# A change to a kernel

A Trainium2 kernel in raw Bass. Each change is traced through the code before it is run; then its result is given, and at the end why.

## The inputs

From the reference program:

~~~python
D_MODEL = 1024
BATCH = 1
SEQ = 256
DEPTH = 2
DEC_BATCH = 8
DEC_SEQ = 4
PAST_LEN = 2048
PAGE_SIZE = 128
N_BRANCH = 4
BRANCH_WIDTH = D_MODEL // N_BRANCH
EPS = 1e-6
GLA_HEADS = 4
GLA_HEAD_K = BRANCH_WIDTH // GLA_HEADS // 2
GLA_HEAD_V = BRANCH_WIDTH // GLA_HEADS
GLA_GATE_RANK = 16
GLA_GATE_TAU = 16.0
GLA_CHUNK = 32
MLA_HEADS = 4
MLA_NOPE_DIM = 64
MLA_ROPE_DIM = 32
MLA_V_DIM = BRANCH_WIDTH // MLA_HEADS
MLA_Q_LORA = 256
MLA_KV_LORA = 128
ROPE_THETA = 10000.0
Q_BLOCK = 128
RWKV_HEADS = 4
RWKV_HEAD = BRANCH_WIDTH // RWKV_HEADS
RWKV_DECAY_LORA = 64
RWKV_A_LORA = 64
RWKV_GATE_LORA = 128
RWKV_LN_EPS = 64e-5
MLSTM_HEADS = 4
MLSTM_HEAD_QK = BRANCH_WIDTH // MLSTM_HEADS
MLSTM_HEAD_V = BRANCH_WIDTH // MLSTM_HEADS
MLSTM_CHUNK = 64
MEM_LEN = 256
CA_HEADS = 4
CA_HEAD_DIM = D_MODEL // CA_HEADS
D_FF = 2816
CONV_W = 3
GLA_SIZES = (GLA_HEADS * GLA_HEAD_K, GLA_HEADS * GLA_HEAD_K, GLA_HEADS * GLA_HEAD_V, GLA_GATE_RANK, GLA_HEADS * GLA_HEAD_V)
~~~

The reference program's inputs, by name, type and shape:

~~~text
x_prompt: float32 [1, 256, 1024]
x_sample: float32 [8, 4, 1024]
mem_prompt: float32 [1, 256, 1024]
cache_ckv: float32 [2, 160, 128, 128]
cache_kpe: float32 [2, 160, 128, 32]
page_table: int32 [8, 16]
cache_mem_k: float32 [2, 8, 256, 4, 256]
cache_mem_v: float32 [2, 8, 256, 4, 256]
state_gla: float32 [2, 8, 4, 32, 64]
state_rwkv: float32 [2, 8, 4, 64, 64]
state_rwkv_shift: float32 [2, 8, 1024]
state_mlstm_c: float32 [2, 8, 4, 64, 64]
state_mlstm_n: float32 [2, 8, 4, 64]
state_mlstm_m: float32 [2, 8, 4]
state_conv: float32 [2, 8, 2, 2816]
norm_pre_mix: float32 [2, 1024]
norm_post_mix: float32 [2, 1024]
norm_pre_ca: float32 [2, 1024]
norm_post_ca: float32 [2, 1024]
norm_pre_ffn: float32 [2, 1024]
norm_post_ffn: float32 [2, 1024]
w_in: float32 [2, 1024, 7352]
gla_w_gate2: float32 [2, 16, 128]
gla_b_gate: float32 [2, 128]
gla_norm: float32 [2, 64]
mla_norm_q: float32 [2, 256]
mla_norm_kv: float32 [2, 128]
mla_w_uq: float32 [2, 256, 384]
mla_w_uk: float32 [2, 4, 128, 64]
mla_w_uv: float32 [2, 4, 128, 64]
rwkv_mu: float32 [2, 1024]
rwkv_w0: float32 [2, 256]
rwkv_w2: float32 [2, 64, 256]
rwkv_a0: float32 [2, 256]
rwkv_a2: float32 [2, 64, 256]
rwkv_g2: float32 [2, 128, 256]
rwkv_k_k: float32 [2, 256]
rwkv_k_a: float32 [2, 256]
rwkv_r_k: float32 [2, 4, 64]
rwkv_ln_w: float32 [2, 256]
rwkv_ln_b: float32 [2, 256]
mlstm_i_bias: float32 [2, 4]
mlstm_f_bias: float32 [2, 4]
mlstm_norm: float32 [2, 256]
w_branch: float32 [2, 4, 256, 1024]
w_out: float32 [2, 1024, 1024]
ca_norm_mem: float32 [2, 1024]
ca_w_q: float32 [2, 1024, 1024]
ca_w_k: float32 [2, 1024, 1024]
ca_w_v: float32 [2, 1024, 1024]
ca_w_o: float32 [2, 1024, 1024]
ffn_w_up: float32 [2, 1024, 5632]
ffn_conv_w: float32 [2, 3, 2816]
ffn_conv_b: float32 [2, 2816]
ffn_w_down: float32 [2, 2816, 1024]
~~~

## The kernel

This version passes the check below. Parts that the changes do not touch are left out, as marked.

~~~python
from contextlib import ExitStack
import numpy as np
import concourse.bass as bass
from concourse import mybir
F32 = mybir.dt.float32
I32 = mybir.dt.int32
ALU = mybir.AluOpType
ACT = mybir.ActivationFunctionType
AX = mybir.AxisListType
P = 128
D = 1024
KD = D // P
L = 2
TP, NB, TS = 256, 8, 4
NS = NB * TS
N = TP + NS
PAGES, PAGE = 16, 128
KV_SLOTS = 7
POOL = NB * PAGES * 5 // 4
KEYS = PAGES * PAGE
FF = 2816
KF = FF // P
MEM = 256
CH = 64
NCH = TP // CH
TT = [(0, 128), (128, 128), (256, NS)]
EXT = 1 + TP + NB * (1 + TS)
# ... lines 28 to 30 left out
SCALE_MLA = 96.0 ** -0.5
SCALE_CA = 256.0 ** -0.5
GQ, GK, GR, CQ, CKV, MIX1, MIX2, MQ, MK, MO, RW = 0, 1, 2, 4, 6, 7, 8, 9, 11, 13, 15
NF = 23
I_AT, GLO_AT, KR_AT, KRS_AT = 0, 32, 64, 96
_v, VEC = 0, {}
for _name, _n in (("pre_mix", 8), ("post_mix", 8), ("pre_ca", 8), ("post_ca", 8), ("pre_ffn", 8), ("post_ffn", 8),
                  ("mem", 8), ("mu", 8), ("w0", 2), ("a0", 2), ("k_k", 2), ("k_a", 2), ("r_k", 2), ("ln_w", 2),
                  ("ln_b", 2), ("ml_norm", 2), ("gla_norm", 1), ("gla_b", 1), ("norm_q", 2), ("norm_kv", 1),
                  ("conv_w", 3 * KF), ("conv_b", KF), ("i_bias", 1), ("f_bias", 1)):
    VEC[_name] = _v
    _v += _n
NVEC = _v
_v, MAT = 0, {}
for _name, _n in (("gate2", 128), ("uq", 2 * 512), ("uk", 2 * 128), ("uv", 4 * 64), ("wa", 256), ("g2", 256)):
    MAT[_name] = _v
# ... lines 47 to 59 stand in the diff
GEMM_BANKS = 4
EARLY = 3
# ... lines 62 to 64 left out
MIXING += [(stage, d, n) for d in range(2, KD) for n in range(4) for stage in ("gate", "up")]
FFN = [("ffn_a", 0)]
# ... lines 67 to 72 stand in the diff
        nonlocal at
# ... lines 74 to 81 stand in the diff
    for stage, d, n in MIXING:
        add(stage, (d, n), *((KD, "act") if stage == "gate" else (2, "dve")))
# ... lines 84 to 97 left out
LOG_EXP, SILU, SIGMOID, GELU = "natural_log_exp_and_others", "silu_and_others", "sigmoid_and_others", "gelu_and_others"
MEM_SQUARES_AT, MEM_SUMS_AT = (2, 3), (3, 3)
TILES, NBLOCK = plan()
NSLOT = -(-NBLOCK // SLOT)
READER = [t[4] for t in TILES]
READ_NO = [READER[:g].count(READER[g]) + 1 for g in range(len(TILES))]
def tiles_of(*stages):
    return [(g, t) for g, t in enumerate(TILES) if t[0] in stages]
# ... lines 106 to 109 left out
    return READ_NO[next(g for g, t in tiles_of("gate") if t[1] == (d, n))]
def slot_done(s):
    end = min((s + 1) * SLOT, NBLOCK)
# ... lines 113 to 124 stand in the diff
    "gla_tensor": ("gla_z", "gla_turned", "gla_att", "gla_ds", "gla_o", "gla_ss"),
    "gla_scalar": ("gla_log", "gla_exp", "gla_sq", "gla_r"),
# ... lines 127 to 137 left out
}
SERIES = {stage: series for series, stages in STAGES.items() for stage in stages}
# ... lines 140 to 145 stand in the diff
            return ctx.enter_context(nc.sbuf_tensor(name, shape, dt))
        sems = {}
        def S(name):
            name = SERIES.get(name, name)
# ... lines 150 to 161 stand in the diff
        O = sb("o_branches", [P, KD, N])
        SQ = sb("squares", [P, KD, N])
        PR = sb("projected", [P, RW, N])
        RE = sb("rwkv_projected", [P, 8, EXT])
        VT = sb("values_by_token", [P, 3, 512])
        RS = sb("rstd", [P, N])[:, :]
        r_hs = sb("rwkv_last_rows", [P, 8, NB])
# ... lines 169 to 171 left out
        ps = ctx.enter_context(nc.psum_tensor("banks", [P, 8, 512], F32))
# ... lines 173 to 180 left out
            return a, word + n
        def C(name, n=None, rows=P, r0=0):
# ... lines 183 to 189 stand in the diff
        eps, eps_r, one = C("eps"), C("eps_r"), C("one")
        kv, w0 = [], 0
# ... lines 192 to 214 left out
        g_st, w0 = carve(w0, NCH + 1, 64)
        g_ra, w0 = carve(w0, 2, N)
        g_s0, w0 = carve(w0, NB, 64)
        g_s1, _ = carve(g0, NB, 64)
# ... lines 219 to 223 left out
        m_kt, _ = carve(g0, 4, 512)
        m_ck, w0 = carve(w0, N)
        m_cktok, w0 = carve(w0, 3, P)
        m_kp, w0 = carve(w0, N)
# ... lines 228 to 235 left out
        m_pt, _ = carve(g0, 2, 4, P)
# ... lines 237 to 259 left out
        l_mo, w0 = carve(w0, 1 + NB)
        l_m0, w0 = carve(w0, NB)
# ... lines 262 to 267 left out
        l_c0, w0 = carve(w0, 2, NB * 64)
        l_n0, w0 = carve(w0, 2, NB)
# ... lines 270 to 275 left out
        l_cp, w0 = carve(w0, 2, 64)
        l_np, w0 = carve(w0, 2)
# ... lines 278 to 306 left out
        r_st, w0 = carve(w0, 2, 64)
        r_s0, w0 = carve(w0, 2, NB * 64)
        r_ub = prf[:, 0:2048].rearrange("p (h n) -> p h n", h=4)
        r_vb = prf[:, 2048:4096].rearrange("p (h n) -> p h n", h=4)
        r_sh, w0 = carve(w0, 8, 1 + NB)
# ... lines 312 to 320 left out
        RW_TOKENS = ((6, 7), (6, 7), (0, 0))
# ... lines 322 to 326 left out
        c_mkt, w0 = carve(w0, KD, MEM)
        c_mv, w0 = carve(w0, 2, D)
# ... lines 329 to 345 left out
        f_s, w0 = carve(w0, KF, 2 * NB)
        f_o, w0 = carve(w0, KF, 2 * (1 + NB))
# ... lines 348 to 359 left out
        def read_done(eng, stage):
            g = tiles_of(stage)[-1][0]
            eng.wait_ge(*at("bank_read_" + READER[g], READ_NO[g]))
        class Steps:
            def __init__(self, eng, chain):
                self.eng, self.chain, self.n = eng, chain, {}
# ... lines 366 to 422 stand in the diff
                                for p in range(PAGES)]
# ... lines 424 to 434 stand in the diff
                        slot(s)
                    for i in range(KV_LENT):
                        sp.wait_ge(*at("gemm_done", slot_done(LENT + lent_slots(i)[1] - RING)))
                        cache(own + i)
                    for b in range(KV_SLOTS, NB):
                        cache(b)
                    for s in range(LENT, NSLOT):
# ... lines 442 to 497 stand in the diff
                    def put(out, lhs, rhs):
                        return mm(out, lhs, rhs, start=True, stop=True, skip_group_check=True)
# ... lines 500 to 503 left out
                    def fence(ins):
                        fences[0] += 1
                        ins.then_inc(S("rows_free"), 1)
                        pe.wait_ge(*at("rows_free", fences[0]))
# ... lines 508 to 510 left out
                    def gemm(g, rhs, lhs=None, width=N, normed=None):
                        stage, _, first, n, _ = TILES[g]
                        if g >= GEMM_BANKS:
                            h = g - GEMM_BANKS
                            pe.wait_ge(*at("bank_read_" + READER[h], READ_NO[h]))
                        bank = g % GEMM_BANKS
                        if lhs is None:
                            for k in range(n):
                                slot_here(first + k)
                                if normed:
                                    pe.wait_ge(*at(normed + "_done", k + 1))
                                last = mm(ps[:, bank, 0:width], block_of(first + k), rhs(k), start=k == 0, stop=k == n - 1)
                        else:
                            for k in range(n // 4):
                                slot_here(first + 4 * k)
                                i = first + 4 * k
                                four = ring[:, i // SLOT % RING, i % SLOT * P:(i % SLOT + 4) * P]
                                a = lhs(k)
                                last = mm(ps[0:a.shape[1], bank, :], a, four, start=k == 0, stop=k == n // 4 - 1)
                        last.then_inc(S("gemm_done"), 1)
                    def slot_here(i):
                        s = i // SLOT
                        if s >= arrived[0]:
                            pe.wait_ge(*at(f"slot_full{s % RING}", 16 * (s // RING + 1)))
                            arrived[0] = s + 1
                    def sum_squares(name, ks=range(KD), sq=SQ):
                        for k in ks:
                            pe.wait_ge(*at(name + "_sq", k + 1))
                            last = mm(ps[:, 7, 0:sq.shape[2]], C("ones"), sq[:, k, :], start=k == 0, stop=k == KD - 1)
                            if k == KD - 1:
                                last.then_inc(S(name + "_ss"), 1)
                    def projection(stage, rhs, norm):
# ... lines 543 to 545 left out
                        mm(ps[:, 7, 0:N], C("ones"), SQ[:, 0, :], start=True, stop=False)
                        pe.wait_ge(*at(norm + "_sq", KD))
# ... lines 548 to 554 stand in the diff
                                slot_here(t[2] + k)
                                last = mm(ps[:, g % GEMM_BANKS, 0:N], block_of(t[2] + k), H[:, k, :], start=k == 0, stop=k == KD - 1)
                                if k == KD - 1:
                                    last.then_inc(S("gemm_done"), 1)
# ... lines 559 to 567 stand in the diff
                    for g, t in tiles_of("in_tok"):
                        c0, n = TT[t[1]]
# ... lines 570 to 986 left out
                    for g, t in tiles_of("mem_k"):
# ... lines 988 to 1024 left out
                    def mem_scores(g):
                        for b in (2 * g, 2 * g + 1):
# ... lines 1027 to 1032 left out
                            last.then_inc(S("ca_ss_s"), 1)
                    def mem_turns(g):
                        pe.wait_ge(*at("ca_pn_s", g + 1))
# ... lines 1036 to 1039 left out
                        last.then_inc(S("ca_pt_s"), 1)
# ... lines 1041 to 1045 left out
                    for b in range(NB):
                        i = NB + b
                        pe.wait_ge(*at("ca_pts", b // 2 + 1))
# ... lines 1049 to 1055 left out
                        last.then_inc(S("ca_o_s"), 1)
# ... lines 1057 to 1059 left out
                    last.then_inc(S("ca_ot"), 1)
# ... lines 1061 to 1063 left out
                    for g, t in tiles_of("ffn_a", "ffn_g")[EARLY:]:
                        gemm(g, lambda k: H[:, k, :], normed="pre_ffn" if t[:2] == ("ffn_a", 2) else None)
# ... lines 1066 to 1075 stand in the diff
                        step(A(out, in_, ACT.Copy), signal)
                    def wait(name, n=1):
                        act.wait_ge(*at(name, n))
                    def tile_ready(g):
                        wait("gemm_done", g + 1)
                    def rms(name, rs=RS):
                        wait(name + "_ss")
                        step(A(rs, ps[:, 7, 0:rs.shape[1]], ACT.Ln, bias=eps, scale=1.0 / D))
                        step(A(rs, rs, ACT.Exp, scale=-0.5), name + "_rstd")
                    def squares(name, src, gained, sq=SQ, after=None):
# ... lines 1086 to 1091 stand in the diff
                            else:
                                step(A(gained[:, k, :], src[:, k, :], ACT.Identity, scale=V(name, k)), name + "_gained")
                                step(A(sq[:, k, :], src[:, k, :], ACT.Square), name + "_sq")
                    def into(stage, dst, name=None):
                        for g, t in tiles_of(stage):
# ... lines 1097 to 1099 left out
                            src = ps[:, g % GEMM_BANKS, 0:N]
                            if name:
                                step(A(SQ[:, t[1], :], src, ACT.Square), name + "_sq")
# ... lines 1103 to 1113 stand in the diff
                            if j == RW:
                                wait("halo")
# ... lines 1116 to 1127 left out
                    for g, t in tiles_of("in_tok"):
                        if t[1] == 1:
                            wait("gla_cum")
                            step(A(g_eb, g_cum, ACT.Exp, scale=1.0 / 16))
                            step(A(g_enb, g_cum, ACT.Exp, scale=-1.0 / 16))
                            step(A(g_ebe, g_t2, ACT.Exp, scale=1.0 / 16), "gla_exp")
# ... lines 1134 to 1139 stand in the diff
                    wait("gla_ss")
                    step(A(g_ra, ps[:, 0:2, 0:N], ACT.Ln, bias=eps, scale=1.0 / 64))
# ... lines 1142 to 1148 left out
                    for qt in range(2):
                        nk = (qt + 1) * P
                        wait("mla_max", qt + 1)
                        for h in range(4):
                            c = h % 2 * 256
                            step(A(m_p[qt][:, h, 0:nk], ps[:, 2 * qt + h // 2, c:c + nk], ACT.Exp, bias=m_nm[qt][:, h:h + 1],
                                   scale=SCALE_MLA, accum_out=m_sum[qt][:, h:h + 1]), "mla_p" if h == 3 else None)
                    for qt in range(2):
                        wait("mla_pt", qt + 1)
# ... lines 1158 to 1160 left out
                        wait("mla_ol", qt + 1)
                        copy(m_ol[:, :, qt * P:(qt + 1) * P], ps[:, 6, :].rearrange("p (h t) -> p h t", h=4), "mla_olc")
                    def exps(g):
                        wait("mla_nm", g + 1)
# ... lines 1165 to 1170 left out
                    for b in range(NB):
# ... lines 1172 to 1174 left out
                        for j in range(5):
                            n = 5 * b + j
                            wait("pages_turned", n + 1)
                            if b:
                                wait("page_scores", b)
# ... lines 1180 to 1222 left out
                    def rw_tokens(i):
                        n = TT[i][1]
                        for k, j in enumerate(RW_TOKENS[i]):
                            wait("rw_tok", 2 * i + k + 1)
                            copy(r_tok[i][0:n, 2 * k:2 * k + 2, :], ps[0:n, j, :].rearrange("p (a b) -> p a b", a=2), "rw_tokc")
                    def rw_level(level):
                        j, i = RW_LEVELS[level]
                        n = TT[i][1]
                        wait("rw_x", level + 1)
                        copy(r_x[i][0:n, :, 0:n], ps[0:n, RW_BANKS[i][0], 0:4 * n].rearrange("p (h s) -> p h s", h=4), "rw_xc")
                    def rw_bv_gt(i):
                        n, (bv, gt) = TT[i][1], RW_BG[i]
                        wait("rw_bg", i + 1)
# ... lines 1236 to 1243 left out
                    for c in range(NCH):
                        s = slice(64 * (c % 2), 64 * (c % 2) + 64)
                        wait("rw_u", c + 1)
# ... lines 1247 to 1250 left out
                    wait("rw_u", 5)
# ... lines 1252 to 1254 left out
                    wait("rw_ds", 5)
# ... lines 1256 to 1260 left out
                    step(A(r_s, r_s, ACT.Exp, scale=-0.5), "rw_r")
                    tables(SIGMOID)
# ... lines 1263 to 1269 stand in the diff
                            wait("load_mem", 16)
                            squares("mem", c_mem, c_mem, c_mkt)
# ... lines 1272 to 1276 left out
                    for g, t in tiles_of("mem_k"):
# ... lines 1278 to 1292 left out
                    for qt in range(2):
                        wait("ca_max", qt + 1)
                        for h in range(4):
                            c, k = h % 2 * MEM, 4 * qt + h
                            step(A(c_p[qt][:, h, :], ps[:, 2 * qt + h // 2, c:c + MEM], ACT.Exp, bias=c_nm[:, k:k + 1],
                                   scale=SCALE_CA, accum_out=c_sum[:, k:k + 1]), "ca_p" if h == 3 else None)
                    for qt in range(2):
                        wait("ca_pt", qt + 1)
                        copy(c_pt, ps[:, 4:6, :].rearrange("p b (h t) -> p b h t", h=4), "ca_ptc")
                        wait("ca_o", qt + 1)
                        copy(H[:, :, qt * P:(qt + 1) * P].rearrange("p (a d) t -> p a d t", a=2),
                             ps[:, 6:8, :].rearrange("p a (d t) -> p a d t", d=4), "ca_oc")
                    for g in range(NB // 2):
                        wait("ca_max_s", g + 1)
                        for b in (2 * g, 2 * g + 1):
                            step(A(c_ps[:, b, :], ps[:, g, b % 2 * MEM:(b % 2 + 1) * MEM], ACT.Exp, bias=c_nm[:, b:b + 1],
                                   scale=SCALE_CA, accum_out=c_sum[:, b:b + 1]), "ca_p_s" if b % 2 else None)
                    wait("ca_o_s", NB)
                    copy(c_po, ps[:, 0, 0:256], "ca_po")
                    wait("ca_ot")
# ... lines 1313 to 1319 left out
                    wait("conv_halo", 2)
                    a_tiles = tiles_of("ffn_a")
                    for k in range(KF + 1):
                        if k < KF:
                            g, t = a_tiles[k]
                            if k >= 2:
                                tile_ready(g)
                                wait("conv_state", k - 1)
# ... lines 1328 to 1330 left out
                        if k >= 1:
                            wait("conv", k)
                            step(A(f_c[:, (k - 1) % 2, :], f_c[:, (k - 1) % 2, :], ACT.Gelu), "gelu")
# ... lines 1334 to 1346 stand in the diff
                    def tt(out, a, b, op, signal=None):
                        step(v.tensor_tensor(out, a, b, op), signal)
# ... lines 1349 to 1357 left out
                    def fill(out, value, signal=None):
                        step(v.memset(out, value), signal)
                    MUL, ADD, SUB, MAX, MIN = ALU.mult, ALU.add, ALU.subtract, ALU.max, ALU.min
                    def normed(name, dst, rs=RS):
# ... lines 1362 to 1364 left out
                    def scaled_late(name, tiles):
                        wait(name + "_rstd")
                        for k in range(KD):
                            if k < KD - 1:
                                wait(name + "_early", k + 1)
                            else:
                                wait("gemm_done", tiles[-1][0] + 1)
                            tt(H[:, k, :], H[:, k, :], RS, MUL, name + "_done")
                    def residual(name):
                        for k in range(1, KD - 1):
                            wait(name + "_sq", k + 1)
                            tt(SQ[:, 0, :], SQ[:, 0, :], SQ[:, k, :], ADD, name + "_folded" if k == KD - 2 else None)
                        wait(name + "_rstd")
# ... lines 1378 to 1390 stand in the diff
                    wait("gla_log")
                    stt(g_t2, g_t1, 0.0, g_t3, MIN, SUB)
                    step(v.tensor_tensor_scan(g_cum, C("reset", N), g_t2, 0.0, MUL, ADD))
# ... lines 1394 to 1413 left out
                    wait("load_gla", 16)
# ... lines 1415 to 1424 left out
                    wait("stores", 32)
# ... lines 1426 to 1490 left out
                    step(v.tensor_tensor_scan(l_b[0:4, :], C("reset_m", N, 4), l_x[0:4, :], 0.0, MUL, ADD))
# ... lines 1492 to 1588 left out
                        step(v.tensor_tensor_scan(r_cs[:, hp, :], C("reset", N), r_s[:, hp, :], 0.0, MUL, ADD))
# ... lines 1590 to 1652 left out
                        tt(tile_of(r_tt, i), tile_of(r_tt, i), bank(i, RW_BANKS[i][2]), ADD, "rw_t")
# ... lines 1654 to 1695 left out
                    for g, t in tiles_of("up"):
# ... lines 1697 to 1722 left out
                    for g in range(NB // 2):
# ... lines 1724 to 1732 left out
                        wait("ca_pt_s", g + 1)
# ... lines 1734 to 1739 left out
                    wait("load_conv", 16)
                    g_tiles = tiles_of("ffn_g")
                    for k in range(KF + 1):
                        if k < KF:
# ... lines 1744 to 1746 left out
                            if k < 2:
                                wait("gemm_done", g + 1)
                                src = ps[:, g % GEMM_BANKS, :]
# ... lines 1750 to 1752 left out
                            else:
                                wait("bank_read_act", READ_NO[g])
# ... lines 1755 to 1762 left out
                        if k >= 1:
                            j = k - 1
                            g, t = g_tiles[j]
                            wait("gelu", k)
                            wait("gemm_done", g + 1)
                            c, src = f_c[:, j % 2, :], ps[:, g % GEMM_BANKS, :]
                            tt(f_f[:, j, 0:TP], c[:, 0:TP], src[:, 0:TP], MUL)
                            tt(smp(f_f[:, j, :]), per_batch(c[:, TP:EXC - 2], 2 + TS)[:, :, 2:2 + TS],
                               per_batch(src[:, TP:N], TS), MUL, "bank_read_dve")
# ... lines 1772 to 1789 stand in the diff
    "shift_ps": (L, P, 8, 1 + NB), "ml_c_p": (L, P, 2, 64), "ml_c_s": (L, P, 2, NB * 64), "ml_n_p": (L, P, 2),
    "ml_n_s": (L, P, 2, NB), "ml_m_ps": (L, 4, 1 + NB), "conv_ps": (L, P, KF, 2 * (1 + NB)),
}
def constants():
# ... lines 1794 to 1819 left out
    group, key = np.arange(P)[None, :] // NS, np.arange(P)[None, :] % NS
# ... lines 1821 to 1826 left out
        at = CON["sel_p"] + h // 2 * P + h % 2 * 64
# ... lines 1828 to 1836 left out
    put("reset", np.tile(1.0 - first, (P, 1)))
    first[1:TP] = False
    put("reset_m", np.tile(1.0 - first, (P, 1)))
# ... lines 1840 to 1844 left out
def blocks(w, order="j"):
    k, m = w.shape
    return w.reshape(k // P, P, m // P, P).transpose(2, 0, 1, 3).reshape(-1, P, P)
# ... lines 1848 to 1850 left out
def stream(i, l):
# ... lines 1852 to 1855 left out
    mix1 = np.concatenate([w[:, o_ml + 768:o_ml + 772], z(28), w[:, 512:528], z(16), kr, kr[:, 16:], kr[:, :16]], 1)
    mix2 = np.concatenate([w[:, o_ml + 772:o_ml + 776], z(124)], 1)
# ... lines 1858 to 1864 stand in the diff
    up = np.stack([blocks(i["w_branch"][l, n]).reshape(KD, 2, P, P) for n in range(4)])
    parts += [(gate if stage == "gate" else up)[n, d] for stage, d, n in MIXING]
    mem_v = wide(i["ca_w_v"][l])
# ... lines 1868 to 1876 left out
def kernel(**inputs):
# ... lines 1878 to 1883 left out
    feat = lambda t: np.ascontiguousarray(t.T.reshape(-1, P, t.shape[0]).transpose(1, 0, 2))
# ... lines 1885 to 1889 left out
    def vec(name, t):
# ... lines 1891 to 1895 left out
    for name, src in (("w0", "rwkv_w0"), ("a0", "rwkv_a0"), ("k_k", "rwkv_k_k"), ("k_a", "rwkv_k_a"), ("ln_w", "rwkv_ln_w"),
                      ("ln_b", "rwkv_ln_b"), ("ml_norm", "mlstm_norm"), ("norm_q", "mla_norm_q")):
        vec(name, col(i[src], 2))
    vec("r_k", col(i["rwkv_r_k"].reshape(L, 256), 2))
    vec("gla_norm", np.tile(i["gla_norm"], (1, 2))[:, :, None])
# ... lines 1901 to 1908 left out
    def mat(name, t, r0=0):
# ... lines 1910 to 1937 left out
    t_in = {k: nc.dram_tensor("in_" + k, t.shape, mybir.dt.from_np(t.dtype), kind="ExternalInput").ap()
            for k, t in a.items()}
    t_out = {k: nc.dram_tensor("out_" + k, s, F32, kind="ExternalOutput").ap() for k, s in OUT.items()}
# ... lines 1941 to 1945 left out
    ckv, kpe = tok(o["ckv"]), tok(o["kpe"])
    two = lambda t: t.reshape(L, 2, 64, 2, -1, 64).transpose(0, 4, 3, 1, 2, 5).reshape(L, -1, 4, 64, 64)
    shift = o["shift_ps"].transpose(0, 3, 2, 1).reshape(L, 1 + NB, D)
    rows = lambda t: t.transpose(0, 3, 2, 1).reshape(L, -1, 4, 64)
    conv = o["conv_ps"].transpose(0, 3, 2, 1).reshape(L, 1 + NB, 2, FF)
# ... lines 1951 to 1962 left out
~~~

## The check

Each version is built for the chip and then run in the instruction-level simulator with its race detector on. The run must end, and the outputs must be finite and agree with the reference within bounds. A version can fail by a data race, a semaphore race, a deadlock, NaN or inf, wrong values, a read of memory that it has not written, or a refusal by the build. The simulator fills memory that was never written with NaN and refuses most reads of bytes that still belong to an earlier tile. The race detector takes semaphore waits and drains, with what follows from them, as order. Queue order serves between TensorE's matmuls and transposes, except in the row-tile case below; on another engine it does not order a compute instruction's write after an earlier compute instruction's read, whatever the distance. It also counts as data races, when nothing orders them, two engines on one PSUM bank and 32-partition quadrant, reads included; two matmuls from different row tiles of one tiling mode into one bank and quadrant; and two Pool instructions in which different Q7 cores both read or both write the same 16 partitions, the cores being counted from each operand's start partition. A wait on an engine's compute instruction covers its earlier compute instructions. Most reads of SBUF or PSUM bytes last written under another tensor's name are refused, padding included.

## Change 1, to the kernel above

~~~diff
--- before.py
+++ after.py
@@ -47,13 +47,14 @@
     _v += _n
 NMAT = _v
 _v, CON = 0, {}
-for _name, _n in (("ident", 128), ("ones", 128), ("blk64", 128), ("upper", 128), ("strict", 128), ("upper_s", NS),
+for _name, _n in (("ones", 128), ("eps", 1), ("eps_r", 1), ("one", 1), ("kk_b", 1), ("ident", 128), ("blk64", 128), ("upper", 128), ("strict", 128), ("upper_s", NS),
                   ("strict_s", NS), ("level", 6 * 128), ("level0", 128), ("bias_tok", 128), ("bias_m", 416),
                   ("bias_own", 128), ("sum_own", 128), ("sel_own", 32), ("mem_own", NB), ("sel_h", 4 * 128), ("sel_p", 2 * 128), ("batch", NB), ("cos", N), ("sin", N),
-                  ("reset", N), ("reset_m", N), ("eps", 1), ("eps_r", 1), ("one", 1), ("kk_b", 1)):
+                  ("reset", N), ("reset_m", N)):
     CON[_name] = _v
     _v += _n
 NCON = _v
+NCON1 = CON["ident"]
 SLOT = 16
 RING = 5
 ROW = 160
@@ -67,6 +68,7 @@
 for _j in range(1, KF):
     FFN += [("ffn_a", _j), ("ffn_g", _j - 1)]
 FFN += [("ffn_g", KF - 1)]
+IN_ORDER = [GQ, GK, CQ] + [j for j in range(NF) if j not in (GQ, GK, CQ)]
 def plan():
     tiles, at = [], 0
     def add(stage, index, n, reader, hold=False):
@@ -74,8 +76,8 @@
         tiles.append((stage, index, at, n, reader))
         if not hold:
             at += n
-    for j in range(NF):
-        add("in", j, KD, "act")
+    for j in IN_ORDER:
+        add("in", j, KD, "dve" if j in IN_ORDER[:EARLY] else "act")
     at += (-at) % SLOT
     for i in range(3):
         add("in_tok", i, 4 * KD, "act", hold=i < 2)
@@ -113,12 +115,12 @@
     return next(g + 1 for g, t in enumerate(TILES) if t[2] + t[3] >= end and
                 not any(u[2] < end and u[2] + u[3] > s * SLOT for u in TILES[g + 1:]))
 STAGES = {
-    "norm_squares": ("mem_sq", "post_mix_sq", "pre_ca_sq", "post_ca_sq", "pre_ffn_sq", "post_ffn_sq", "next_sq"),
-    "norm_sums": ("mem_ss", "post_mix_ss", "pre_ca_ss", "post_ca_ss", "pre_ffn_ss", "post_ffn_ss", "next_ss"),
-    "norm_scales": ("mem_rstd", "post_mix_rstd", "pre_ca_rstd", "post_ca_rstd", "pre_ffn_rstd", "post_ffn_rstd",
-                    "next_rstd"),
-    "norm_gained": ("pre_ca_gained", "pre_ffn_gained"),
-    "norm_early": ("pre_ca_early", "pre_ffn_early"),
+    "norm_squares": ("pre_mix_sq", "mem_sq", "post_mix_sq", "pre_ca_sq", "post_ca_sq", "pre_ffn_sq", "post_ffn_sq"),
+    "norm_sums": ("pre_mix_ss", "mem_ss", "post_mix_ss", "pre_ca_ss", "post_ca_ss", "pre_ffn_ss", "post_ffn_ss"),
+    "norm_scales": ("pre_mix_rstd", "mem_rstd", "post_mix_rstd", "pre_ca_rstd", "post_ca_rstd", "pre_ffn_rstd",
+                    "post_ffn_rstd"),
+    "norm_gained": ("pre_mix_gained", "pre_ca_gained", "pre_ffn_gained"),
+    "norm_early": ("pre_mix_early", "pre_ca_early", "pre_ffn_early"),
     "norm_folded": ("post_mix_folded", "post_ca_folded", "post_ffn_folded"),
     "norm_applied": ("pre_mix_done", "mem_done", "post_mix_done", "pre_ca_done", "post_ca_done", "pre_ffn_done",
                      "post_ffn_done"),
@@ -140,6 +142,29 @@
 TIMES = {series: {"norm_squares": KD, "norm_applied": KD, "norm_gained": KD, "norm_early": KD - 1}.get(series, 1)
          for series in STAGES}
 PLACE = {stage: k * TIMES[series] for series, stages in STAGES.items() for k, stage in enumerate(stages)}
+EACH = {series: len(stages) * TIMES[series] for series, stages in STAGES.items()}
+for _n, _names in (
+        (1, "halo first_scaled ca_ot"),
+        (2, "ca_max ca_o ca_oc ca_p ca_pn ca_pt ca_ptc ca_s conv_halo mla_max mla_ol mla_olc mla_p mla_pn mla_pt mla_ptc mla_s"),
+        (3, "rw_bg rw_bgc rw_pair rw_pairm"),
+        (4, "ca_max_s ca_p_s ca_pn_s ca_pt_s ca_pts ml_e ml_s ml_w mla_max_s mla_maxt mla_nm mla_ols mla_os mla_ot mla_p_s mla_pt_s "
+            "mla_pts mla_top mla_topt rw_st"),
+        (5, "rw_ds rw_u rw_uc"),
+        (6, "rw_tok rw_tokc"),
+        (8, "ca_o_s ca_ss_s mixed mla_pv page_scores rotated_packed"),
+        (10, "rows_free"),
+        (11, "rw_off rw_t rw_x rw_xc rw_y"),
+        (16, "load_conv load_gla load_m0 load_mat load_mem load_rw load_shift stores_conv"),
+        (22, "conv conv_state gelu"),
+        (32, "load_ml stores_mem"),
+        (40, "pages_copied pages_turned"),
+        (48, "stores_rw"),
+        (64, "ca_full0 ca_full1 ca_full2 ca_full3 stores"),
+        (80, "stores_ml")):
+    EACH.update(dict.fromkeys(_names.split(), _n))
+EACH.update({"gemm_done": len(TILES), "bank_read_act": READER.count("act"), "bank_read_dve": READER.count("dve")})
+EACH.update({f"slot_full{k}": 16 * len(range(k, NSLOT, RING)) for k in range(RING)})
+EACH.update({f"kv_full{k}": 16 * PAGES * len(range(k, NB, KV_SLOTS)) for k in range(KV_SLOTS)})
 def program(nc, t_in, t_out):
     with ExitStack() as ctx:
         def sb(name, shape, dt=F32):
@@ -150,12 +175,15 @@
             if name not in sems:
                 sems[name] = ctx.enter_context(nc.semaphore(name))
             return sems[name]
+        now = [0]
         def at(name, n=1):
-            return S(name), n + PLACE.get(name, 0)
+            return S(name), n + PLACE.get(name, 0) + now[0] * EACH[SERIES.get(name, name)]
+        def before(name, n=1):
+            return S(name), n + PLACE.get(name, 0) + (now[0] - 1) * EACH[SERIES.get(name, name)]
         ring = sb("weight_ring", [P, RING, SLOT * P])
         con = sb("constants", [P, NCON])
         mat = sb("small_matrices", [P, NMAT])
-        vec = sb("vectors", [P, NVEC])
+        vec = sb("vectors", [P, L, NVEC])
         pages = sb("pages", [1, NB * PAGES], I32)
         X = sb("x_residual", [P, KD, N])
         H = sb("h_normed", [P, KD, N])
@@ -183,7 +211,7 @@
             n = {"ident": P, "ones": P}.get(name, 1) if n is None else n
             return con[r0:r0 + rows, CON[name]:CON[name] + n]
         def V(name, j=0, rows=P):
-            return vec[0:rows, VEC[name] + j:VEC[name] + j + 1]
+            return vec[0:rows, now[0], VEC[name] + j:VEC[name] + j + 1]
         def M(name, a, b, r0=0, r1=P):
             return mat[r0:r1, MAT[name] + a:MAT[name] + b]
         ident = C("ident")
@@ -366,57 +394,31 @@
             def __call__(self, ins, signal=None):
                 name = SERIES.get(signal or self.chain, signal or self.chain)
                 self.n[name] = self.n.get(name, 0) + 1
-                assert signal not in PLACE or 0 < self.n[name] - PLACE[signal] <= TIMES[name], signal
+                own = self.n[name] - now[0] * EACH.get(name, 0)
+                assert signal not in PLACE or 0 < own - PLACE[signal] <= TIMES[name], signal
+                assert name == self.chain or 0 < own <= EACH[name], (name, own)
                 ins.then_inc(S(name), 1)
                 self.eng.wait_ge(S(name), self.n[name])
         dq = {}
         def dma(eng, name, dst, src):
             dq[name] = dq.get(name, 0) + 16
             eng.dma_start(dst, src).then_inc(S(name), 16)
+        def dram(layer, name, group=t_in):
+            return group[name][layer]
         with nc.Block() as block:
             @block.sync
             def _(sp):
-                sp.dma_start(con[:, :], t_in["const"]).then_inc(S("load_once"), 16)
-                sp.dma_start(X[:, :, :], t_in["x"]).then_inc(S("load_once"), 16)
-                sp.dma_start(pages[:, :], t_in["pages"]).then_inc(S("load_once"), 16)
-                sp.wait_ge(*at("load_once", 48))
-            @block.scalar
-            def _(act):
-                act.wait_ge(S("load_once"), 48)
                 for k in range(KD):
-                    nc.scalar.activation(SQ[:, k, :], X[:, k, :], ACT.Square).then_inc(S("first_sq"), 1)
-                act.wait_ge(S("first_ss"), 1)
-                nc.scalar.preload_act_table_set(LOG_EXP)
-                nc.scalar.activation(RS, ps[:, 7, 0:N], ACT.Ln, bias=eps, scale=1.0 / D).then_inc(S("first_rms"), 1)
-                act.wait_ge(S("first_rms"), 1)
-                nc.scalar.activation(RS, RS, ACT.Exp, scale=-0.5).then_inc(S("first_rms"), 1)
-                act.wait_ge(S("first_rms"), 2)
-            @block.tensor
-            def _(pe):
-                pe.wait_ge(S("load_once"), 48)
-                for k in range(KD):
-                    pe.wait_ge(S("first_sq"), k + 1)
-                    last = nc.tensor.matmul(ps[:, 7, 0:N], C("ones"), SQ[:, k, :], start=k == 0, stop=k == KD - 1)
-                last.then_inc(S("first_ss"), 1)
-                pe.wait_ge(S("first_ss"), 1)
-        with nc.Fori(0, L) as layer:
-            def dram(name, group=t_in):
-                a = group[name][bass.ds(layer, 1)]
-                k = len(a.shape)
-                if k == 3:
-                    return a.rearrange("o p a -> (o p) a")
-                if k == 4:
-                    return a.rearrange("o p a b -> (o p) a b")
-                return a.rearrange("o p a b c -> (o p) a b c")
-            def dram_out(name):
-                return dram(name, t_out)
-            with nc.Block() as block:
-                @block.sync
-                def _(sp):
+                    sp.dma_start(X[:, k, :], t_in["x"][:, k, :]).then_inc(S("load_x"), 16)
+                sp.dma_start(pages[:, :], t_in["pages"]).then_inc(S("load_pages"), 16)
+                for layer in range(L):
+                    now[0] = layer
                     def slot(s):
                         if s >= RING:
                             sp.wait_ge(*at("gemm_done", slot_done(s - RING)))
-                        src = t_in["w"][bass.ds(layer, 1), s].rearrange("o p a -> (o p) a")
+                        elif layer:
+                            sp.wait_ge(*before("gemm_done", slot_done(next(r for r in range(NSLOT - RING, NSLOT) if r % RING == s))))
+                        src = t_in["w"][layer, s]
                         sp.dma_start(ring[:, s % RING, :], src).then_inc(S(f"slot_full{s % RING}"), 16)
                     def cache(b):
                         at_b = [sp.value_load(pages[0:1, b * PAGES + p:b * PAGES + p + 1], min_val=0, max_val=POOL - 1)
@@ -424,11 +426,18 @@
                         if b >= KV_SLOTS:
                             sp.wait_ge(*at("mla_pv", b - KV_SLOTS + 1))
                         for p, page in enumerate(at_b):
-                            src = t_in["pool"][bass.ds(layer, 1), bass.ds(page, 1)].rearrange("o g p a -> (o g p) a")
+                            src = t_in["pool"][layer, bass.ds(page, 1)].rearrange("g p a -> (g p) a")
                             sp.dma_start(kv[b % KV_SLOTS][:, p, :], src).then_inc(S(f"kv_full{b % KV_SLOTS}"), 16)
                     own = KV_SLOTS - KV_LENT
                     for s in range(N_IN):
                         slot(s)
+                        if s == RING - 1:
+                            if layer == 0:
+                                sp.dma_start(con[:, NCON1:], t_in["const"][:, NCON1:]).then_inc(S("load_con"), 16)
+                                sp.wait_ge(S("load_pages"), 16)
+                            else:
+                                sp.wait_ge(*before("gemm_done", len(TILES)))
+                                sp.wait_ge(*before("stores_conv", 16))
                         if s >= RING - 1 and (s - RING + 1) % 3 == 0 and (s - RING + 1) // 3 < own:
                             cache((s - RING + 1) // 3)
                     for s in range(N_IN, LENT):
@@ -442,56 +451,70 @@
                         if s < LENT + 4:
                             sp.wait_ge(*at("mla_pv", own + 1 + max(i for i in range(KV_LENT) if lent_slots(i)[0] <= s - LENT)))
                         slot(s)
-                @block.gpsimd
-                def _(pool):
-                    dma(pool, "load_vec", vec[:, :], dram("vec"))
-                    dma(pool, "load_shift", r_hs[:, :, :], dram("shift"))
-                    dma(pool, "load_mat", mat[:, :], dram("mat"))
-                    dma(pool, "load_gla", g_s0[:, :, :], dram("gla"))
-                    dma(pool, "load_m0", l_m0[0:4, :], dram("ml_m"))
+                for k in range(KD):
+                    sp.wait_ge(*at("post_ffn_done", k + 1))
+                    sp.dma_start(t_out["y"][:, k, :], X[:, k, :]).then_inc(S("store_y"), 16)
+                sp.wait_ge(S("store_y"), 16 * KD)
+            @block.gpsimd
+            def _(pool):
+                dma(pool, "load_shift", r_hs[:, :, :], dram(0, "shift"))
+                dma(pool, "load_mat", mat[:, :], dram(0, "mat"))
+                dma(pool, "load_gla", g_s0[:, :, :], dram(0, "gla"))
+                dma(pool, "load_m0", l_m0[0:4, :], dram(0, "ml_m"))
+                for layer in range(L):
+                    now[0] = layer
                     pool.wait_ge(*at("gla_state"))
-                    dma(pool, "stores", dram_out("gla_p"), g_st[:, NCH, :])
-                    dma(pool, "stores", dram_out("gla_s"), g_s1[:, :, :])
+                    if layer + 1 < L:
+                        dma(pool, "load_shift", r_hs[:, :, :], dram(layer + 1, "shift"))
+                    dma(pool, "stores", dram(layer, "gla_p", t_out), g_st[:, NCH, :])
+                    dma(pool, "stores", dram(layer, "gla_s", t_out), g_s1[:, :, :])
                     pool.wait_ge(*at("mla_norm"))
-                    dma(pool, "stores", dram_out("ckv"), m_ck[:, :])
-                    dma(pool, "stores", dram_out("kpe"), m_kp[0:32, :])
+                    dma(pool, "stores", dram(layer, "ckv", t_out), m_ck[:, :])
+                    dma(pool, "stores", dram(layer, "kpe", t_out), m_kp[0:32, :])
                     pool.wait_ge(*at("mla_done"))
                     pool.wait_ge(*at("stores", 64))
-                    dma(pool, "load_ml", l_c0[:, :, :], dram("ml_c"))
-                    dma(pool, "load_ml", l_n0[:, :, :], dram("ml_n"))
+                    dma(pool, "load_ml", l_c0[:, :, :], dram(layer, "ml_c"))
+                    dma(pool, "load_ml", l_n0[:, :, :], dram(layer, "ml_n"))
                     pool.wait_ge(*at("ml_state"))
-                    dma(pool, "stores_ml", dram_out("ml_c_s"), l_c0[:, :, :])
-                    dma(pool, "stores_ml", dram_out("ml_n_s"), l_n0[:, :, :])
-                    dma(pool, "stores_ml", dram_out("ml_c_p"), l_cp[:, :, :])
-                    dma(pool, "stores_ml", dram_out("ml_n_p"), l_np[:, :])
-                    dma(pool, "stores_ml", dram_out("ml_m_ps"), l_mo[0:4, :])
+                    dma(pool, "stores_ml", dram(layer, "ml_c_s", t_out), l_c0[:, :, :])
+                    dma(pool, "stores_ml", dram(layer, "ml_n_s", t_out), l_n0[:, :, :])
+                    dma(pool, "stores_ml", dram(layer, "ml_c_p", t_out), l_cp[:, :, :])
+                    dma(pool, "stores_ml", dram(layer, "ml_n_p", t_out), l_np[:, :])
+                    dma(pool, "stores_ml", dram(layer, "ml_m_ps", t_out), l_mo[0:4, :])
                     pool.wait_ge(*at("stores_ml", 80))
                     pool.wait_ge(*at("ml_done"))
-                    dma(pool, "load_rw", r_s0[:, :, :], dram("rwkv"))
+                    dma(pool, "load_rw", r_s0[:, :, :], dram(layer, "rwkv"))
                     pool.wait_ge(*at("rw_state"))
-                    dma(pool, "stores_rw", dram_out("rwkv_s"), r_s0[:, :, :])
-                    dma(pool, "stores_rw", dram_out("rwkv_p"), r_st[:, :, :])
-                    dma(pool, "stores_rw", dram_out("shift_ps"), r_sh[:, :, :])
+                    if layer + 1 < L:
+                        dma(pool, "load_mat", mat[:, :], dram(layer + 1, "mat"))
+                    dma(pool, "stores_rw", dram(layer, "rwkv_s", t_out), r_s0[:, :, :])
+                    dma(pool, "stores_rw", dram(layer, "rwkv_p", t_out), r_st[:, :, :])
+                    dma(pool, "stores_rw", dram(layer, "shift_ps", t_out), r_sh[:, :, :])
                     pool.wait_ge(*at("rw_done"))
                     pool.wait_ge(*at("stores_rw", 48))
                     dma(pool, "load_mem", c_mem[:, :, :], t_in["mem"])
                     for i in range(2 * NB):
                         if i >= 4:
                             pool.wait_ge(*at("ca_ss_s", i - 3) if i < 4 + NB else at("ca_o_s", i - 3 - NB))
-                        src = t_in["mem_k" if i < NB else "mem_v"][bass.ds(layer, 1), i % NB].rearrange("o p a -> (o p) a")
+                        src = t_in["mem_k" if i < NB else "mem_v"][layer, i % NB]
                         dma(pool, f"ca_full{i % 4}", c_kv[i % 4][:, :], src)
                         if i == 3:
                             read_done(pool, "mem_v1")
-                            dma(pool, "stores_mem", dram_out("mem_kt"), c_mkt[:, :, :])
-                            dma(pool, "stores_mem", dram_out("mem_v"), c_mv[:, :, :])
+                            dma(pool, "stores_mem", dram(layer, "mem_kt", t_out), c_mkt[:, :, :])
+                            dma(pool, "stores_mem", dram(layer, "mem_v", t_out), c_mv[:, :, :])
                     pool.wait_ge(*at("ca_oc_s"))
                     pool.wait_ge(*at("stores_mem", 32))
-                    dma(pool, "load_conv", f_s[:, :, :], dram("conv"))
+                    dma(pool, "load_conv", f_s[:, :, :], dram(layer, "conv"))
+                    if layer + 1 < L:
+                        dma(pool, "load_gla", g_s0[:, :, :], dram(layer + 1, "gla"))
+                        dma(pool, "load_m0", l_m0[0:4, :], dram(layer + 1, "ml_m"))
                     pool.wait_ge(*at("conv_state", KF))
-                    dma(pool, "stores_conv", dram_out("conv_ps"), f_o[:, :, :])
+                    dma(pool, "stores_conv", dram(layer, "conv_ps", t_out), f_o[:, :, :])
                     pool.wait_ge(*at("stores_conv", 16))
-                @block.tensor
-                def _(pe):
+            @block.tensor
+            def _(pe):
+                for layer in range(L):
+                    now[0] = layer
                     mm = nc.tensor.matmul
                     def add(out, lhs, rhs):
                         return mm(out, lhs, rhs, start=False, stop=True, skip_group_check=True)
@@ -548,7 +571,8 @@
                         mm(ps[:, 7, 0:N], C("ones"), SQ[:, KD - 1, :], start=False, stop=True).then_inc(S(norm + "_ss"), 1)
                     def early(tiles, norm):
                         for g, t in tiles:
-                            pe.wait_ge(*at("bank_read_" + READER[g - GEMM_BANKS], READ_NO[g - GEMM_BANKS]))
+                            if g >= GEMM_BANKS:
+                                pe.wait_ge(*at("bank_read_" + READER[g - GEMM_BANKS], READ_NO[g - GEMM_BANKS]))
                         for k in range(KD):
                             pe.wait_ge(*at(norm + "_gained", k + 1))
                             for g, t in tiles:
@@ -559,9 +583,14 @@
                             if k < KD - 1:
                                 last.then_inc(S(norm + "_early"), 1)
                             sum_squares(norm, [k])
-                    for g, t in tiles_of("in"):
-                        gemm(g, lambda k: H[:, k, :], normed="pre_mix" if t[1] == 0 else None)
+                    if layer == 0:
+                        pe.wait_ge(S("load_first"), 32)
+                    early(tiles_of("in")[:EARLY], "pre_mix")
+                    for g, t in tiles_of("in")[EARLY:]:
+                        gemm(g, lambda k: H[:, k, :], normed="pre_mix" if t[1] == IN_ORDER[EARLY] else None)
                     read_done(pe, "in")
+                    if layer == 0:
+                        pe.wait_ge(S("load_con"), 16)
                     pe.wait_ge(*at("load_mat", 16))
                     put(ps[:, 4, 0:N], M("gate2", 0, P, GLO_AT, GLO_AT + 16), PR[GLO_AT:GLO_AT + 16, MIX1, :])\
                         .then_inc(S("gla_z"), 1)
@@ -1066,10 +1095,13 @@
                     pe.wait_ge(*at("first_scaled"))
                     read_done(pe, "ffn_g")
                     projection("down", lambda k: f_f[:, k, :], "post_ffn")
-                    sum_squares("next")
-                @block.scalar
-                def _(act):
-                    step = Steps(act, "act_step")
+            @block.scalar
+            def _(act):
+                act.dma_start(con[:, 0:NCON1], t_in["const"][:, 0:NCON1]).then_inc(S("load_first"), 16)
+                act.dma_start(vec[:, :, :], t_in["vec"].rearrange("l p n -> p l n")).then_inc(S("load_first"), 16)
+                step = Steps(act, "act_step")
+                for layer in range(L):
+                    now[0] = layer
                     A = nc.scalar.activation
                     tables = nc.scalar.preload_act_table_set
                     def copy(out, in_, signal=None):
@@ -1086,6 +1118,10 @@
                         for k in range(KD):
                             if after:
                                 wait(after, k + 1)
+                            elif name == "pre_mix" and layer:
+                                act.wait_ge(*before("post_ffn_done", k + 1))
+                            elif name == "pre_mix":
+                                act.wait_ge(S("load_x"), 16 * (k + 1))
                             if name == "mem":
                                 step(A(sq[:, k, :], src[:, k, :], ACT.Square), name + "_sq")
                                 step(A(gained[:, k, :], src[:, k, :], ACT.Identity, scale=V(name, k)))
@@ -1103,11 +1139,13 @@
                                 step(A(dst[:, t[1], :], src, ACT.Identity, scale=V(name, t[1])), "bank_read_act")
                             else:
                                 copy(dst[:, t[1], :], src, "bank_read_act")
-                    wait("load_vec", 16)
-                    for k in range(KD):
-                        step(A(H[:, k, :], X[:, k, :], ACT.Identity, scale=V("pre_mix", k)), "pre_mix_gained")
+                    if layer == 0:
+                        tables(LOG_EXP)
+                        act.wait_ge(S("load_first"), 32)
+                    squares("pre_mix", X, H)
+                    rms("pre_mix")
                     tables(SILU)
-                    for g, t in tiles_of("in"):
+                    for g, t in tiles_of("in")[EARLY:]:
                         tile_ready(g)
                         j, src = t[1], ps[:, g % GEMM_BANKS, :]
                         if j >= RW:
@@ -1134,6 +1172,7 @@
                         tile_ready(g)
                         n = TT[t[1]][1]
                         copy(VT[0:n, t[1], :], ps[0:n, g % GEMM_BANKS, :], "bank_read_act")
+                    wait("bank_read_dve", EARLY)
                     step(A(O[:, 5:8, :], PR[:, CQ:CQ + 3, :], ACT.Square), "mla_sq")
                     wait("gla_o")
                     step(A(SQ[:, 0:2, :], ps[:, 6:8, 0:N], ACT.Square), "gla_sq")
@@ -1263,7 +1302,7 @@
                     for g, t in tiles_of("gate")[4:]:
                         d, n = t[1]
                         if d >= 2:
-                            wait("bank_read_dve", 4 * (d - 1) + n + 1)
+                            wait("bank_read_dve", next(READ_NO[u] for u, t in tiles_of("up") if t[1] == (d - 1, n)))
                         tile_ready(g)
                         step(A(SQ[:, n, :], ps[:, g % GEMM_BANKS, 0:N], ACT.Sigmoid), "bank_read_act")
                         if (d, n) == MEM_SQUARES_AT:
@@ -1334,13 +1373,11 @@
                     tables(LOG_EXP)
                     into("down", O, "post_ffn")
                     rms("post_ffn")
-                    for k in range(KD):
-                        wait("post_ffn_done", k + 1)
-                        step(A(SQ[:, k, :], X[:, k, :], ACT.Square), "next_sq")
-                    rms("next")
-                @block.vector
-                def _(dve):
-                    step = Steps(dve, "dve_step")
+            @block.vector
+            def _(dve):
+                step = Steps(dve, "dve_step")
+                for layer in range(L):
+                    now[0] = layer
                     v = nc.vector
                     def wait(name, n=1):
                         dve.wait_ge(*at(name, n))
@@ -1378,13 +1415,17 @@
                         for k in range(KD):
                             tt(O[:, k, :], O[:, k, :], RS[:, :], MUL)
                             tt(X[:, k, :], X[:, k, :], O[:, k, :], ADD, name + "_done")
-                    wait("load_vec", 16)
-                    for k in range(KD):
-                        wait("pre_mix_gained", k + 1)
-                        tt(H[:, k, :], H[:, k, :], RS, MUL, "pre_mix_done")
+                    fill(RE[:, :, 0:1], 0.0)
                     wait("load_shift", 16)
-                    fill(RE[:, :, 0:1], 0.0)
                     copy(RE[:, :, 1 + TP:EXT].rearrange("p a (b t) -> p a b t", t=1 + TS)[:, :, :, 0], r_hs[:, :, :], "halo")
+                    in_tiles = tiles_of("in")[:EARLY]
+                    scaled_late("pre_mix", in_tiles)
+                    for g, t in in_tiles:
+                        wait("gemm_done", g + 1)
+                        tt(PR[:, t[1], :], ps[:, g % GEMM_BANKS, 0:N], RS, MUL, "bank_read_dve")
+                    if layer == 0:
+                        dve.wait_ge(S("load_first"), 32)
+                        dve.wait_ge(S("load_con"), 16)
                     wait("gla_z")
                     ts(g_t1, ps[:, 4, 0:N], V("gla_b"), None, ADD)
                     stt(g_t2, g_t1, -1.0, g_t1, MUL, MIN, "gla_abs")
@@ -1772,18 +1813,6 @@
                             if j == 0:
                                 tt(f_f[:, 0, :], f_f[:, 0, :], RS, MUL, "first_scaled")
                     residual("post_ffn")
-            with nc.Block() as block:
-                @block.gpsimd
-                def _(pool):
-                    pool.dma_reset()
-                    for name in sorted(sems):
-                        if name != "load_once":
-                            pool.sem_clear(sems[name])
-        with nc.Block() as block:
-            @block.sync
-            def _(sp):
-                sp.dma_start(t_out["y"], X[:, :, :]).then_inc(S("store_y"), 16)
-                sp.wait_ge(S("store_y"), 16)
 OUT = {
     "y": (P, KD, N), "ckv": (L, P, N), "kpe": (L, 32, N), "mem_kt": (L, P, KD, MEM), "mem_v": (L, P, 2, D),
     "gla_p": (L, P, 64), "gla_s": (L, P, NB, 64), "rwkv_p": (L, P, 2, 64), "rwkv_s": (L, P, 2, NB * 64),
@@ -1858,7 +1887,7 @@
     feat = np.concatenate([w[:, 0:256], w[:, 528:784], w[:, o_mla:o_mla + 384], mix1, mix2, w[:, o_ml:o_ml + 512],
                            w[:, o_ml + 776:o_ml + 1032], w[:, o_rw:o_rw + 1024]], 1)
     tok = np.concatenate([w[:, 256:512], w[:, o_ml + 512:o_ml + 768]], 1)
-    parts = [blocks(feat)]
+    parts = [blocks(feat).reshape(NF, KD, P, P)[IN_ORDER].reshape(-1, P, P)]
     parts.append(np.zeros((-len(parts[0]) % SLOT, P, P), np.float32))
     parts.append(wide(tok))
     gate = blocks(w[:, o_g:]).reshape(4, KD, KD, P, P)
~~~

### Trace

1. Hunks in order.
 - `CON` is reordered so that `ones, eps, eps_r, one, kk_b` come first; `NCON1 = CON["ident"]` = 128+4 = 132.
 - `IN_ORDER` puts GQ, GK, CQ first; these three "in" tiles get reader "dve".
 - `STAGES` gains the pre_mix stages and drops the next stages. `EACH` gives increments per layer. `at` adds `now[0] * EACH`; `before` uses the previous layer.
 - `vec` becomes `[P, L, NVEC]`.
 - The prologue blocks, the `Fori`, the semaphore clear and the final store block go. One Block unrolls the layers.
 - SP loads X in eight DMAs on `load_x`, pages on `load_pages`, the rest of `con` on `load_con`, and stores y by feature block.
 - Pool prefetches shift, mat, gla and m0 for layer+1.
 - PE uses `early` for the first three tiles. ACT does `squares("pre_mix", X, H)` and `rms`. DVE does `scaled_late` and reads three banks.
 - The host reorders the feature blocks by `IN_ORDER`.

2. Constants. ACT loads `con[:, 0:NCON1]` and `vec` on `load_first`, 16 each, and every reader waits for the full 32: PE before `early`, ACT before `squares`, DVE before `V("gla_b", ...)`. `eps` lies at column 128, inside the first part. `ident`, `reset` and the others are in the second part; PE waits `load_con` 16 before the gate2 matmul and DVE waits it before the scan. The two DMAs write disjoint columns. This closes for the printed readers.

3. Tile plan. The first three tiles hold blocks 0-7, 8-15 and 16-23. `early` runs k outermost: at k=0 it calls `slot_here` with 0, 8, 16, so slots 0, 0, 1. At k=1 slot 0 is already counted in `arrived`. `gemm_done` rises in tile order at k=7. Banks 0, 1, 2 hold the accumulations, bank 7 the sum of squares, so no two groups share a bank. The host reorders by the same `IN_ORDER`, so block and tile agree. Closed by `blocks(feat).reshape(NF, KD, P, P)[IN_ORDER]`.

4. Could the skipped bank wait for `g < GEMM_BANKS` let layer 1 overwrite banks still being read? PE waits `pre_mix_gained` 1 of layer 1. ACT issues that after `act.wait_ge(*before("post_ffn_done", k + 1))`, itself after `into("down", ...)` and `rms("post_ffn")`. Each ACT step waits its own increment, so ACT's reads of the down banks and of bank 7 are finished. DVE's `ffn_g` reads precede its residual. Tile 3 goes to bank 3 under the same order; tile 4 waits `bank_read_dve` for tile 0. Closed.

5. H and RS. ACT writes gained H; PE reads it raw; DVE multiplies H[:, k] by RS after `pre_mix_early` k+1 for k=0..6 and after `gemm_done` 3 for k=7. `norm_early` has 7 per stage, matching `if k < KD - 1`. The three banks are multiplied by RS instead, which gives the same product. `gemm` of `IN_ORDER[3]` = GR = 2 waits `pre_mix_done` k+1. In layer 1, RS is rewritten only after `pre_mix_ss`, which needs all eight squares, which need all eight `post_ffn_done`; the residual has then finished with RS. Closed.

6. Moved reader counts. `bank_read_dve` now begins with three reads, so the up tiles' numbers shift by 3. The old `4 * (d - 1) + n + 1` becomes a lookup of `READ_NO` for the up tile (d-1, n). For d=2, n=0 this is the number of up tile (1,0), as required. ACT reads `PR[:, CQ:CQ + 3, :]` after `wait("bank_read_dve", EARLY)`. Uses in lines left out cannot be checked.

7. Weight ring across layers. Slot s<5 in layer 1 waits `before("gemm_done", slot_done(r))`, where r is the last slot of layer 0 with r%5 == s. That gemm already waited for that slot's `slot_full`, so the earlier increment has landed in full before the next one is issued. `EACH` for `slot_full{k}` is 16 times the number of slots in that position, so the base is exact. Each ring position has its own semaphore, with one DMA in flight. Closed.

8. Prefetches. `load_shift` for layer 1 is issued after `gla_state`. DVE copied `r_hs` in "halo" at the layer's start, so the printed read has ended if DVE makes `gla_state`; its producer is left out. `load_mat` for layer 1 follows `rw_state`; `load_gla` and `load_m0` follow `ca_oc_s`. Whether `g2` is read later, or `g_s0` lies under the FFN buffers, depends on lines left out. Caches of layer 1 wait for all of layer 0's `gemm_done` and for `stores_conv` 16. No finding here.

9. Loading X. SP runs `sp.dma_start(X[:, k, :], t_in["x"][:, k, :]).then_inc(S("load_x"), 16)` for k=0..7 with no wait between. All eight are in flight on one semaphore, which can reach 128. ACT, in `squares`, runs `act.wait_ge(S("load_x"), 16 * (k + 1))` and then reads `X[:, k, :]`. Is a value of 16 evidence that DMA 0 has landed?

10. Following it: a DMA's 16 is made of increments from separate SDMA engines. With 128 partitions, sixteen engines each add 1 as they finish. If DMA 0 has 15 engines done and a fast engine has already finished DMA 1, the value is 16 while one engine's partitions of X[:, 0, :] are still not written. The Trainium skill's DMA page (DMA: Bandwidth & Descriptors) says just this: two DMAs in flight on one semaphore let an intermediate multiple of 16 pass early, and it asks for one semaphore per in-flight slot. It also says completion is not FIFO for an issuing engine, so the shared SP queue does not rescue the wait.

11. Does another wait cover it? Before `squares`, ACT waits only `load_first` 32, which concerns `con` and `vec`. For k=0..6 the thresholds 16..112 can be met by different sets of increments; only 128 at k=7 is unambiguous. The first square and first Identity of X run at 16. The removed prologue waited `load_once` for its full 48, so the partial wait is new.

12. Contrast with other shared semaphores. `load_first` is waited at its full 32 and `store_y` at its full 16*8. `load_ml` totals 32 and `stores_ml` 80, with Pool waiting the whole 80. `ca_full{i % 4}` and `slot_full{s % RING}` are split so that one DMA per semaphore is outstanding. `load_x` alone has printed waits on intermediate values with later DMAs unheld.

13. The y store. SP waits `post_ffn_done` k+1 with `now[0]` = 1, and DVE increments that once per finished X[:, k, :] step, in order. The total is then awaited. Closed.

14. Weighing. The counts per layer, the banks, H, RS and the ring close on printed lines. The prefetches rest partly on unseen lines. The `load_x` waits are the first fault met, at ACT's first `load_x` wait of layer 0: the wait for 16 can be met by increments of any of eight DMAs. A detector that takes only waits as order should report it as a semaphore race, unless it treats DMAs of one queue as ordered. The unordered X read is the same fault seen as data. The forecast is a semaphore race on `load_x`.

Verdict before the run: it fails with a semaphore race (chance of passing: 27 in 100).

### Result

The version failed with a semaphore race.

~~~text
SemaphoreRace: Activation (I-11096) waits for semaphore $100 load_x >= 16, which can be met by SP (I-52) (incremented it to 16) and also by SP (I-59) (incremented it to 128): on hardware the wait may pass after either.
~~~

## Trying a fix

Steps 9 to 11 found this: Activation I-11096 waits for `load_x` >= 16, while SP I-52 and I-59 are the first and eighth of the unheld block loads. Each block needs its own semaphore, preserving blockwise loading. The eight stores on `store_y` are awaited only in full.

~~~diff
--- before.py
+++ after.py
@@ -410,5 +410,5 @@
             def _(sp):
                 for k in range(KD):
-                    sp.dma_start(X[:, k, :], t_in["x"][:, k, :]).then_inc(S("load_x"), 16)
+                    sp.dma_start(X[:, k, :], t_in["x"][:, k, :]).then_inc(S(f"load_x{k}"), 16)
                 sp.dma_start(pages[:, :], t_in["pages"]).then_inc(S("load_pages"), 16)
                 for layer in range(L):
@@ -1122,5 +1122,5 @@
                                 act.wait_ge(*before("post_ffn_done", k + 1))
                             elif name == "pre_mix":
-                                act.wait_ge(S("load_x"), 16 * (k + 1))
+                                act.wait_ge(S(f"load_x{k}"), 16)
                             if name == "mem":
                                 step(A(sq[:, k, :], src[:, k, :], ACT.Square), name + "_sq")
~~~

Each `load_x{k}` receives one DMA's 16 in the whole run, so its wait can pass only after that block has landed. The patch adds seven semaphores. The main risk is a second fault hidden by the first: the prefetches of `mat`, `gla` and `ml_m` for the next layer rest on left-out carves and readers. Chance of passing: 72 in 100.

The patched version passed the check.

The pass confirms that eight semaphores, each with one DMA, cure the fault while ACT still takes X block by block; nothing of the change is given up. "Each block needs its own semaphore" is too strong: by the rule, one wait for 128 before ACT's first read of X would cure it too, without that overlap; no run tried it. The prefetches showed no fault in the check, though no run tested them alone; the patched version was not run on a chip.

## Why change 1 failed

The deciding rule is in the message and on the Trainium skill's page "DMA: Bandwidth & Descriptors": with DMAs in flight together on one semaphore, only the full sum shows that any given one has landed. Before the change, the prologue loaded X in one DMA on `load_once`, and ACT waited for all 48 of that semaphore.

On a chip, ACT could square and scale an `X[:, 0, :]` that is only partly loaded.

The trace in hindsight. Steps 9 to 11 decided it, and they hold: the eight loads are unheld, and every threshold below 128 is ambiguous.

Step 6, on the moved reader counts, and step 8, on the prefetches, rested partly on left-out lines. The patched version keeps those lines and passes, so no fault there shows in the simulator.

Step 14 treats the unordered read of X as the same fault seen as data, and the patch removes both.

To carry over. When one load with a full wait is split into several DMAs that are consumed piece by piece, check whether any wait stops at an intermediate count while later DMAs on that semaphore can already be in flight. If so, give each DMA in flight its own semaphore, wait for the full sum before the first use, or hold each later DMA until the earlier ones have landed.
